# A change to a kernel

A Trainium2 kernel in Tile. Each change is traced through the code before it is run; then its result is given, and at the end why.

## The inputs

From the reference program:

~~~python
D_MODEL = 1024
BATCH = 1
SEQ = 256
DEPTH = 2
GRID_W = 64
Q_BLOCK = 128
ROPE_THETA = 10000.0
EPS = 1e-6
D_FF = 2816
GQA_HEADS = 8
GQA_KV_HEADS = 2
GQA_HEAD_DIM = 64
SC_WIDTH = 512
SC_KERNEL = 3
MLA_HEADS = 8
MLA_Q_LORA = 384
MLA_KV_LORA = 256
MLA_NOPE = 64
MLA_ROPE = 32
MLA_V = 64
LRU_WIDTH = 512
LRU_BLOCKS = 8
LRU_BLOCK_W = LRU_WIDTH // LRU_BLOCKS
LRU_CONV = 4
LRU_C = 8.0
N_BRANCH = 4
BRANCH_W = 512
IN_SIZES = (
    GQA_HEADS * GQA_HEAD_DIM,
    GQA_KV_HEADS * GQA_HEAD_DIM,
    GQA_KV_HEADS * GQA_HEAD_DIM,
    3 * SC_WIDTH,
    MLA_Q_LORA,
    MLA_KV_LORA,
    MLA_ROPE,
    2 * LRU_WIDTH,
    N_BRANCH * D_MODEL,
)
IN_TOTAL = sum(IN_SIZES)
kernel_name = "hybrid_gqa_shortconv_mla_rglru_macaron_encoder"
~~~

The reference program's inputs, by name, type and shape:

~~~text
x: float32 [1, 256, 1024]
ffn1_norm: float32 [2, 1024]
ffn1_wi: float32 [2, 1024, 5632]
ffn1_wo: float32 [2, 2816, 1024]
mix_norm: float32 [2, 1024]
w_in: float32 [2, 1024, 8096]
gqa_q_norm: float32 [2, 64]
gqa_k_norm: float32 [2, 64]
sc_conv_w: float32 [2, 3, 512]
sc_conv_b: float32 [2, 512]
mla_qa_norm: float32 [2, 384]
mla_wq_up: float32 [2, 384, 768]
mla_kva_norm: float32 [2, 256]
mla_wkv_up: float32 [2, 256, 1024]
mla_q_norm: float32 [2, 96]
mla_k_norm: float32 [2, 96]
lru_conv_w: float32 [2, 4, 512]
lru_conv_b: float32 [2, 512]
lru_wa: float32 [2, 2, 8, 64, 64]
lru_ba: float32 [2, 2, 512]
lru_wx: float32 [2, 2, 8, 64, 64]
lru_bx: float32 [2, 2, 512]
lru_lambda: float32 [2, 2, 512]
w_branch: float32 [2, 4, 512, 1024]
w_out: float32 [2, 1024, 1024]
ffn2_norm: float32 [2, 1024]
ffn2_wi: float32 [2, 1024, 5632]
ffn2_wo: float32 [2, 2816, 1024]
~~~

## The kernel

This version passes the check below.

~~~python
import math
from contextlib import ExitStack
import concourse.bass as bass
import concourse.tile as tile
from concourse import mybir
from concourse._compat import with_exitstack
F32 = mybir.dt.float32
F32R = mybir.dt.float32r
AF = mybir.ActivationFunctionType
ALU = mybir.AluOpType
AX = mybir.AxisListType
PSUM = bass.MemoryType.PSUM
DEPTH = 2
D = 1024
T = 256
P = 128
KT = D // P
DFF = 2816
KF = DFF // P
EPS = 1e-6
QL = 384
KVL = 256
HD = 64
MD = 96
C_QKV = 0
C_BG = 768
C_CG = 1280
C_XS = 1792
C_LAT = 2304
C_LG = 2976
C_XB = 3488
C_GATE = 4000
N_LAT = QL + KVL + 32
N_QKV = 768
NPAR = 91
O_N1, O_NM, O_N2 = 0, 8, 16
O_SCW, O_SCB = 24, 36
O_LCW, O_LCB = 40, 56
O_BA, O_BX, O_LAM = 60, 68, 76
O_QA, O_KVA, O_GQ, O_GK = 84, 87, 89, 90
NROW = 192
O_CT = 2 * NROW
O_CM = O_CT + 256
NTAB = O_CM + 128
MAXC = 2048
UNIT = 1024
FIRST = 7
EARLY = 10
LAG = 2
START = (0, -1, 1, 2, 3, -1, 4, 5, -1, 6, 7, -1, 10, 11, 12, -1, 13, 14, 15, 16, 17)
class Weights:
    AHEAD = 2
    def __init__(self, nc, flat=None, order=None, raw_pool=None, hi_pool=None, lo_pool=None):
        self.nc, self.flat = nc, flat
        self.raw_pool, self.hi_pool, self.lo_pool = raw_pool, hi_pool, lo_pool
        self.recording = order is None
        self.order = [] if self.recording else order
        self.chunks = [] if self.recording else chunks_of(order)
        self.spare = None
        self.ci, self.off, self.loaded, self.ready, self.now = 0, 0, [], [], []
    def load(self):
        if self.recording:
            return
        units = self.chunks[self.ci]
        cols = sum(p[4] for u in units for p in u)
        if self.ci < FIRST:
            raw = self.spare("raw")
        else:
            raw = self.raw_pool.tile([P, MAXC], F32, tag="raw", name="raw")
        src = self.flat[self.off : self.off + P * cols].rearrange("(p c) -> p c", p=P)
        self.nc.sync.dma_start(raw[:, :cols], src)
        self.off += P * cols
        self.ci += 1
        at = 0
        for u in units:
            self.loaded.append((u, raw, at))
            at += sum(p[4] for p in u)
    def split(self):
        if self.recording:
            return ()
        if not self.loaded:
            self.load()
        u, raw, at = self.loaded.pop(0)
        w = sum(p[4] for p in u)
        hi = self.hi_pool.tile([P, UNIT], F32R, tag="hi", name="hi")
        lo = self.lo_pool.tile([P, UNIT], F32R, tag="lo", name="lo")
        src = raw[:, at : at + w]
        a = self.nc.scalar.copy(hi[:, :w], src)
        b = self.nc.vector.tensor_tensor(lo[:, :w], src, hi[:, :w].bitcast(F32), op=ALU.subtract)
        out, o = [], 0
        for p in u:
            out.append((p, hi[:, o : o + p[4]], lo[:, o : o + p[4]]))
            o += p[4]
        self.ready.append(out)
        return a, b
    def next(self, *piece):
        if self.recording:
            self.order.append(piece)
            return Null(), Null()
        if not self.now:
            while len(self.ready) <= self.AHEAD and (self.loaded or self.ci < len(self.chunks)):
                self.split()
            self.now = self.ready.pop(0)
        p, hi, lo = self.now.pop(0)
        assert p == piece, (p, piece)
        return hi, lo
def chunks_of(order):
    units, cur, n = [], [], 0
    for p in order:
        if cur and n + p[4] > (UNIT if len(units) > 1 else 256 + 256 * len(units)):
            units.append(cur)
            cur, n = [], 0
        cur.append(p)
        n += p[4]
    units.append(cur)
    chunks, cur, n = [], [], 0
    for i, u in enumerate(units):
        w = sum(p[4] for p in u)
        if cur and (n + w > MAXC or i <= FIRST):
            chunks.append(cur)
            cur, n = [], 0
        cur.append(u)
        n += w
    chunks.append(cur)
    return chunks
class Null:
    def __getattr__(self, name):
        return self
    def __call__(self, *args, **kwargs):
        return self
    def __getitem__(self, key):
        return self
    def __enter__(self):
        return self
    def __exit__(self, *exc):
        return False
@with_exitstack
def hybrid_encoder(ctx: ExitStack, tc: tile.TileContext, xT, par, rows, ident_d, flat, out, order=None):
    nc = tc.nc
    A, V, G, TE = nc.scalar, nc.vector, nc.gpsimd, nc.tensor
    const = ctx.enter_context(tc.tile_pool(name="const", bufs=1))
    xp = ctx.enter_context(tc.tile_pool(name="xp", bufs=1))
    raw_pool = ctx.enter_context(tc.tile_pool(name="raw_pool", bufs=3))
    hi_pool = ctx.enter_context(tc.tile_pool(name="hi_pool", bufs=4))
    lo_pool = ctx.enter_context(tc.tile_pool(name="lo_pool", bufs=4))
    mp = ctx.enter_context(tc.tile_pool(name="mp", bufs=1))
    sp = ctx.enter_context(tc.tile_pool(name="sp", bufs=2))
    ps = ctx.enter_context(tc.tile_pool(name="ps", bufs=8, space=PSUM))
    W = Weights(nc, flat, order, raw_pool, hi_pool, lo_pool)
    def bank(name):
        return ps.tile([P, 512], F32, tag="ps", name=name)
    def m4(name, dt=F32, cols=1024):
        assert cols <= 1040
        return mp.tile([P, 1040], dt, tag="m4", name=name, bufs=16)[:, :cols]
    W.spare = m4
    def m3(name, dt=F32, cols=768):
        return mp.tile([P, 768], dt, tag="m3", name=name, bufs=10)[:, :cols]
    def t2k(name, dt=F32):
        return sp.tile([P, 512], dt, tag="t2k", name=name, bufs=10)
    def small(name, shape, bufs=2):
        return sp.tile(shape, F32, tag="s_" + name, name=name, bufs=bufs)
    def mm(out, lhs, rhs, start, stop):
        TE.matmul(out, lhs[0], rhs[0], start=start, stop=False)
        TE.matmul(out, lhs[0], rhs[1], start=False, stop=False)
        TE.matmul(out, lhs[1], rhs[0], start=False, stop=stop)
    def split(hi, lo, src, scale=None):
        if scale is None:
            a = A.copy(hi, src)
            b = V.tensor_tensor(lo, src, hi.bitcast(F32), op=ALU.subtract)
        else:
            a = A.activation(hi, src, AF.Copy, scale=scale)
            b = V.scalar_tensor_tensor(lo, src, scale, hi.bitcast(F32), op0=ALU.mult, op1=ALU.subtract)
        return a, b
    ones = const.tile([P, 1], F32, name="ones")
    V.memset(ones, 1.0)
    warm = const.tile([P, 1], F32, name="warm")
    A.copy(warm, ones)
    prm = const.tile([P, DEPTH * NPAR], F32, name="prm")
    xg = xp.tile([P, KT + KT * T], F32, name="xg")
    gains, x = xg[:, :KT], xg[:, KT:].rearrange("p (k t) -> p k t", t=T)
    cuts = [0] + [KT + k * T for k in (2, 4, 6, 8)]
    for a, b in zip(cuts, cuts[1:]):
        nc.sync.dma_start(xg[:, a:b], xT[:, a:b])
        W.load()
    for _ in range(EARLY - 4):
        W.load()
    ident = const.tile([P, P], F32, name="ident")
    tab = const.tile([P, NTAB], F32, name="tab")
    for dst, src in ((ident, ident_d), (prm, par), (tab, rows)):
        tc.keep_in_program_order(nc.sync.dma_start(dst, src))
    def col(l, o, n=1):
        if l == 0 and o + n <= KT:
            return gains[:, o : o + n]
        return prm[:, l * NPAR + o : l * NPAR + o + n]
    mhalf = const.tile([P, 32], F32, name="mhalf")
    V.memset(mhalf, -0.5)
    chp = const.tile([P, DEPTH, 8], F32, name="chp")
    chn = const.tile([P, DEPTH, 8], F32, name="chn")
    hba = const.tile([P, DEPTH, 16], F32, name="hba")
    gqk = const.tile([P, DEPTH], F32, name="gqk")
    def prepare_parameters():
        lam = small("lam", [P, DEPTH, 8], 1)
        z = small("lz", [P, DEPTH, 8], 1)
        s = small("ls", [P, DEPTH, 8], 1)
        s2 = small("ls2", [P, DEPTH, 8], 1)
        acc = small("lacc", [P, DEPTH, 8], 1)
        eb = small("leb", [P, DEPTH, 8], 1)
        for l in range(DEPTH):
            V.tensor_copy(lam[:, l, :], col(l, O_LAM, 8))
            V.tensor_scalar(hba[:, l, :], col(l, O_BA, 16), 0.5, None, op0=ALU.mult)
            V.tensor_tensor(gqk[:, l : l + 1], col(l, O_GQ), col(l, O_GK), op=ALU.mult)
        V.memset(eb, math.e)
        V.scalar_tensor_tensor(acc, lam, -1.0, lam, op0=ALU.mult, op1=ALU.min)
        G.tensor_tensor(z, eb, acc, op=ALU.pow)
        G.tensor_scalar(s, z, 2.0, None, op0=ALU.add)
        V.reciprocal(s, s)
        G.tensor_tensor(s, s, z, op=ALU.mult)
        G.tensor_tensor(s2, s, s, op=ALU.mult)
        G.tensor_scalar(acc, s2, 1.0 / 17, 1.0 / 15, op0=ALU.mult, op1=ALU.add)
        for n in (13, 11, 9, 7, 5, 3, 1):
            G.tensor_tensor(acc, acc, s2, op=ALU.mult)
            G.tensor_scalar(acc, acc, 1.0 / n, None, op0=ALU.add)
        G.tensor_tensor(acc, acc, s, op=ALU.mult)
        V.tensor_scalar(s2, lam, -1.0, 0.0, op0=ALU.mult, op1=ALU.max)
        V.scalar_tensor_tensor(acc, acc, 2.0, s2, op0=ALU.mult, op1=ALU.add)
        V.tensor_scalar(chp, acc, 2.0, None, op0=ALU.mult)
        V.tensor_scalar(chn, acc, -4.0, None, op0=ALU.mult)
    ct = tab[:, O_CT : O_CT + 256].rearrange("p (s b d) -> p s b d", s=2, b=2)
    cm = tab[:, O_CM : O_CM + 128].rearrange("p (s b d) -> p s b d", s=2, b=2)
    def rope_tables(l):
        out = []
        for name, base, o, d in (("gq", ct, 0, 64), ("gk", ct, 64, 64), ("mq", cm, 128, 32), ("mk", cm, 160, 32)):
            g = tab[:, l * NROW + o : l * NROW + o + d]
            cg = sp.tile([P, 2, d], F32, tag="cg" + name, name="cg" + name, bufs=1)
            sg = sp.tile([P, 2, d], F32, tag="sg" + name, name="sg" + name, bufs=1)
            q = d // 4
            for b in range(2):
                G.tensor_tensor(cg[:, b, :], base[:, 0, b, :], g, op=ALU.mult)
                s4 = base[:, 1, b, :].rearrange("p (r h e) -> p r h e", r=2, h=2)
                o4 = sg[:, b, :].rearrange("p (r h e) -> p r h e", r=2, h=2)
                g4 = g.rearrange("p (r h e) -> p r h e", r=2, h=2)
                for h in range(2):
                    G.tensor_tensor(o4[:, :, h, :], s4[:, :, h, :], g4[:, :, 1 - h, :], op=ALU.mult)
            out.append((cg, sg))
        return out
    def rope_swap(tmp, src, tabs, b, heads, d):
        q = d // 4
        t5, s5 = (t.rearrange("p h (r s e) -> p h r s e", r=2, s=2) for t in (tmp, src))
        g4 = tabs[1][:, b, :].rearrange("p (r s e) -> p r s e", r=2, s=2)
        for s in range(2):
            G.tensor_tensor(
                t5[:, :, :, s, :], s5[:, :, :, 1 - s, :], g4[:, :, s, :].unsqueeze(1).to_broadcast([P, heads, 2, q]), op=ALU.mult
            )
    def rope_cos(dst, src, tabs, b, heads, d):
        V.tensor_tensor(dst, src, tabs[0][:, b, :].unsqueeze(1).to_broadcast([P, heads, d]), op=ALU.mult)
    class Norm:
        def __init__(self, l, gcol):
            self.l, self.gcol, self.first = l, gcol, l == 0 and gcol == O_N1
            self.hi = [m4("xh", F32R).rearrange("p (k t) -> p k t", t=T) for _ in range(2)]
            self.lo = [m4("xl", F32R).rearrange("p (k t) -> p k t", t=T) for _ in range(2)]
            self.acc, self.squared = small("acc", [P, T]), 0
            self.pairs = [(self.hi[k // 4][:, k % 4, :], self.lo[k // 4][:, k % 4, :]) for k in range(KT)]
        def add(self, k):
            return split(*self.pairs[k], x[:, k, :], scale=col(self.l, self.gcol + k))
        def square(self, k):
            if self.first and k % 4 == 0:
                self.sq = m4("sq")
            sq = self.acc if k == 0 else self.sq[:, k % 4 * T : (k % 4 + 1) * T] if self.first else small("sq", [P, T])
            done = [A.square(sq, x[:, k, :])]
            if k > 0:
                done.append(V.tensor_tensor(self.acc, self.acc, sq, op=ALU.add))
            self.squared = k + 1
            return done
        def scale(self):
            for k in range(self.squared, KT):
                self.square(k)
            pr = bank("pr")
            for b in range(2):
                TE.matmul(pr[:, b : b + 1], self.acc[:, b * P : (b + 1) * P], ones, start=True, stop=True)
            ms = small("ms", [P, 2])
            V.tensor_scalar(ms, pr[:, 0:2], 1.0 / D, EPS, op0=ALU.mult, op1=ALU.add)
            self.rt = small("rt", [P, 2])
            G.tensor_tensor(self.rt, ms, mhalf[:, 0:2], op=ALU.pow)
        def scale_rows(self):
            pb = bank("pb")
            for b in range(2):
                TE.matmul(
                    pb[:, b * P : (b + 1) * P],
                    self.rt[:, b : b + 1].to_broadcast([P, P]),
                    ident,
                    start=True,
                    stop=True,
                )
            self.rr = small("rr", [P, T])
            A.copy(self.rr, pb[:, :T])
    def group(dst, name, l, kts, c0, pairs):
        for i, k in enumerate(kts):
            mm(dst, W.next(name, l, k, c0, P), pairs[i], i == 0, i == len(kts) - 1)
    def groups(dsts, name, l, kts, c0s, pairs, late):
        cut = len(kts) - late
        for part in (range(cut), range(cut, len(kts))):
            for dst, c0 in zip(dsts, c0s):
                for i in part:
                    mm(dst, W.next(name, l, kts[i], c0, P), pairs[i], i == 0, i == len(kts) - 1)
    def ffn(l, wi, wo, nrm, nxt):
        hs, ts, hh = [], {}, []
        def gates(c, done=0):
            for j in range(done, 2):
                group(ts["g", c][:, j * T : (j + 1) * T], wi, l, range(KT), (2 * c + j) * P, nrm.pairs)
        def ups(c, done=0):
            for j in range(done, 2):
                group(ts["u", c][:, j * T : (j + 1) * T], wi, l, range(KT), DFF + (2 * c + j) * P, nrm.pairs)
        def scaled(name, c):
            t = t2k(name)
            rr2 = nrm.rr.unsqueeze(1).to_broadcast([P, 2, T])
            V.tensor_tensor(
                t.rearrange("p (j t) -> p j t", t=T), ts.pop((name, c)).rearrange("p (j t) -> p j t", t=T), rr2, op=ALU.mult
            )
            return t
        def silu(c):
            t = scaled("g", c)
            s = ts["s", c] = t2k("s")
            A.activation(s, t, AF.Silu)
        def hidden(c):
            u = scaled("u", c)
            V.tensor_tensor(u, u, ts.pop(("s", c)), op=ALU.mult)
            if c % 2 == 0:
                hh.append((m4("hh", F32R), m4("hl", F32R)))
            o = (c % 2) * 512
            split(*(h[:, o : o + 512] for h in hh[-1]), u)
            for j in range(2):
                hs.append(tuple(h[:, o + j * T : o + (j + 1) * T] for h in hh[-1]))
        for c in range(KF // 2):
            ts["g", c], ts["u", c] = bank("pg"), bank("pu")
            if c == 0:
                groups((ts["g", 0][:, 0:T], ts["u", 0][:, 0:T]), wi, l, range(KT), (0, DFF), nrm.pairs, 2)
                gates(0, 1)
                nrm.scale()
                ups(0, 1)
                continue
            gates(c)
            if c == 1:
                nrm.scale_rows()
                silu(0)
                hidden(0)
            silu(c)
            ups(c)
            hidden(c)
        for n in range(KT):
            po = bank("po")[:, :T]
            group(po, wo, l, range(KF), n * P, hs)
            V.scalar_tensor_tensor(x[:, n, :], po, 0.5, x[:, n, :], op0=ALU.mult, op1=ALU.add)
            nxt(n)
    def scores(lhs, rhs):
        pS = bank("pS").rearrange("p (b t) -> p b t", t=T)
        for b in range(2):
            mm(pS[:, b, :], tuple(a[:, b * P : (b + 1) * P] for a in lhs), rhs, True, True)
        return pS
    def stacked_scores(q, k):
        pS = bank("pS").rearrange("p (b t) -> p b t", t=T)
        for b in range(2):
            for i in range(2):
                TE.matmul(pS[:, b, :], q[:, b * P : (b + 1) * P], k[i], start=i == 0, stop=i == 1)
        return pS
    def exps(pS, scl):
        mx = small("mx", [P, 2], 3)
        V.tensor_reduce(mx, pS, axis=AX.X, op=ALU.max)
        nb = small("nb", [P, 2], 3)
        V.scalar_tensor_tensor(nb, mx, -1.0, scl, op0=ALU.mult, op1=ALU.mult)
        sm = small("sm", [P, 2], 3)
        pe = t2k("pe").rearrange("p (b t) -> p b t", t=T)
        for b in range(2):
            A.activation(
                pe[:, b, :], pS[:, b, :], AF.Exp, bias=nb[:, b : b + 1], scale=scl[:, b : b + 1], accum_out=sm[:, b : b + 1]
            )
        return pe, sm
    def normalise(pe, sm):
        V.reciprocal(sm, sm)
        for b in range(2):
            A.activation(pe[:, b, :], pe[:, b, :], AF.Copy, scale=sm[:, b : b + 1])
    def probs_t(pe):
        pT = bank("pT")
        p3 = pT.rearrange("p (k t) -> p k t", t=T)
        for kb in range(2):
            for b in range(2):
                TE.transpose(p3[:, kb, b * P : (b + 1) * P], pe[:, b, kb * P : (kb + 1) * P], ident)
        hi, lo = t2k("ph", F32R), t2k("pl", F32R)
        split(hi, lo, pT)
        return tuple(a.rearrange("p (k t) -> p k t", t=T) for a in (hi, lo))
    def mixer(l, nrm, tabs, nxt):
        def tok_group(c0, width, wname, pairs, kts):
            pb = [bank("pa")[:, :width] for _ in range(2)]
            for i, k in enumerate(kts):
                w = W.next(wname, l, k, c0, width)
                for b in range(2):
                    lhs = tuple(a[:, b * P : (b + 1) * P] for a in pairs[i])
                    mm(pb[b], lhs, w, i == 0, i == len(kts) - 1)
            return pb
        def evac(pb, outs, o, width, scaled=False):
            for b in range(2):
                if scaled:
                    A.activation(outs[b][:, o : o + width], pb[b], AF.Copy, scale=nrm.rt[:, b : b + 1])
                else:
                    A.copy(outs[b][:, o : o + width], pb[b])
        lat = [m3("lat", cols=N_LAT) for _ in range(2)]
        hl, hq = N_LAT // 2, N_QKV // 2
        pl0 = tok_group(C_LAT, hl, "w_in", nrm.pairs, range(KT))
        nrm.scale()
        pl1 = tok_group(C_LAT + hl, hl, "w_in", nrm.pairs, range(KT))
        nrm.scale_rows()
        A.activation(warm, nrm.rt[:, 0:1], AF.Exp, scale=-1.0)
        evac(pl0, lat, 0, hl, True)
        evac(pl1, lat, hl, hl, True)
        xnh = [m4("xnh", F32R).rearrange("p (k t) -> p k t", t=T) for _ in range(2)]
        xnl = [m4("xnl", F32R).rearrange("p (k t) -> p k t", t=T) for _ in range(2)]
        xn = [(xnh[k // 4][:, k % 4, :], xnl[k // 4][:, k % 4, :]) for k in range(KT)]
        def full_norm(k):
            t = small("xnt", [P, T])
            V.scalar_tensor_tensor(t, x[:, k, :], col(l, O_NM + k), nrm.rr, op0=ALU.mult, op1=ALU.mult)
            split(*xn[k], t)
        qkv = [m3("qkv", cols=N_QKV) for _ in range(2)]
        pq0 = tok_group(C_QKV, hq, "w_in", nrm.pairs, range(KT))
        for k in range(4):
            full_norm(k)
        evac(pq0, qkv, 0, hq, True)
        pq1 = tok_group(C_QKV + hq, hq, "w_in", nrm.pairs, range(KT))
        for k in range(4, KT):
            full_norm(k)
        evac(pq1, qkv, hq, hq, True)
        lss = small("lss", [P, 2, 2], 1)
        lrs = small("lrs", [P, 2, 2], 1)
        krss = small("krss", [P, 2], 1)
        spans = ((0, QL), (QL, KVL))
        def lat_norms():
            for b in range(2):
                for i, (o, w) in enumerate(spans):
                    junk = t2k("junk")
                    A.activation(junk[:, :w], lat[b][:, o : o + w], AF.Square, accum_out=lss[:, b, i : i + 1])
                junk = t2k("junk")
                A.activation(junk[:, :32], lat[b][:, QL + KVL : N_LAT], AF.Square, accum_out=krss[:, b : b + 1])
            for i, (o, w) in enumerate(spans):
                V.tensor_scalar(lss[:, :, i], lss[:, :, i], 1.0 / w, EPS, op0=ALU.mult, op1=ALU.add)
            G.tensor_tensor(
                lrs.rearrange("p a b -> p (a b)"), lss.rearrange("p a b -> p (a b)"), mhalf[:, 0:4], op=ALU.pow
            )
            V.tensor_scalar(krss, krss, 1.0 / MD, EPS, op0=ALU.mult, op1=ALU.add)
        def lat_scale():
            for b in range(2):
                for i, (o, w) in enumerate(spans):
                    A.activation(lat[b][:, o : o + w], lat[b][:, o : o + w], AF.Copy, scale=lrs[:, b, i : i + 1])
        latT = []
        def lat_transpose():
            q = [m3(n, F32R, 3 * T) for n in ("qlh", "qll")]
            kv = [m3(n, F32R, 2 * T) for n in ("kvh", "kvl")]
            for i in range(5):
                dst = tuple(a[:, i * T : (i + 1) * T] for a in q) if i < 3 else tuple(a[:, (i - 3) * T : (i - 2) * T] for a in kv)
                pt = bank("plT")[:, :T]
                for b in range(2):
                    TE.transpose(pt[:, b * P : (b + 1) * P], lat[b][:, i * P : (i + 1) * P], ident)
                split(*dst, pt, scale=col(l, O_QA + i))
                latT.append(dst)
        ssq = small("ssq", [P, 2, 10], 1)
        rsg = small("rsg", [P, 2, 10], 1)
        scg = small("scg", [P, 2, 8], 1)
        qk3 = [qkv[b][:, :640].rearrange("p (h d) -> p h d", d=HD) for b in range(2)]
        def gqa_norms():
            for b in range(2):
                sq = m3("sqg", cols=640)
                A.square(sq, qkv[b][:, :640])
                V.tensor_reduce(ssq[:, b, :], sq.rearrange("p (h d) -> p h d", d=HD), axis=AX.X, op=ALU.add)
            V.tensor_scalar(ssq, ssq, 1.0 / HD, EPS, op0=ALU.mult, op1=ALU.add)
            G.tensor_tensor(
                rsg.rearrange("p a b -> p (a b)"), ssq.rearrange("p a b -> p (a b)"), mhalf[:, 0:20], op=ALU.pow
            )
        rots = []
        twins = {}
        def gqa_rotate(b):
            if b == 0:
                V.tensor_scalar(scg, rsg[:, :, 0:8], HD**-0.5, None, op0=ALU.mult)
            r = m3("rot", cols=640).rearrange("p (h d) -> p h d", d=HD)
            tmp = m3("rtmp", cols=640).rearrange("p (h d) -> p h d", d=HD)
            rope_swap(tmp[:, 0:8, :], qk3[b][:, 0:8, :], tabs[0], b, 8, HD)
            rope_swap(tmp[:, 8:10, :], qk3[b][:, 8:10, :], tabs[1], b, 2, HD)
            rots.append((r, tmp))
        def gqa_rotated(b):
            r, tmp = rots[b]
            rope_cos(r[:, 0:8, :], qk3[b][:, 0:8, :], tabs[0], b, 8, HD)
            rope_cos(r[:, 8:10, :], qk3[b][:, 8:10, :], tabs[1], b, 2, HD)
            for v in range(2):
                qd = t2k("qd")
                a2, b2 = (t[:, 4 * v : 4 * v + 4, :].unsqueeze(2).to_broadcast([P, 4, 2, HD]) for t in (r, tmp))
                V.tensor_tensor(qd.rearrange("p (h w d) -> p h w d", w=2, d=HD), a2, b2, op=ALU.add)
                twins[b, v] = qd
            if b == 0:
                twins["k"] = t2k("kd")
            kr, kd = r[:, 8:10, :], twins["k"][:, b * 256 : b * 256 + 256].rearrange("p (v w d) -> p v w d", v=2, w=2)
            V.tensor_tensor(kr, kr, tmp[:, 8:10, :], op=ALU.add)
            for w in range(2):
                V.tensor_tensor(kd[:, :, w, :], kr, rsg[:, b, 8:10].unsqueeze(2).to_broadcast([P, 2, HD]), op=ALU.mult)
        gq = {}
        def twice(h, pt, o):
            for b in range(2):
                src = twins[b, h // 4] if h < 8 else twins["k"]
                at = (h % 4) * P if h < 8 else (2 * b + h - 8) * P
                TE.transpose(pt[:, o + b * P : o + (b + 1) * P], src[:, at : at + P], ident)
        def gqa_keys():
            k = m4("kT", F32R)
            gq["k"] = [(k[:, v * T : (v + 1) * T], k[:, 512 + v * T : 512 + (v + 1) * T]) for v in range(2)]
            pt = bank("pkT")
            for v in range(2):
                twice(8 + v, pt, v * T)
            split(k[:, :512], k[:, 512:], pt)
        def gqa_queries(v):
            gq["q", v] = q = m4("qT", F32R)
            for i in range(2):
                pt = bank("pqT")
                for j in range(2):
                    twice(4 * v + 2 * i + j, pt, j * T)
                sl = slice(512 * i, 512 * (i + 1))
                A.copy(q[:, sl], pt)
                lo = q[HD:P, sl]
                V.tensor_tensor(lo, pt[HD:P, :], lo.bitcast(F32), op=ALU.subtract)
        def gqa_values():
            gq["v"] = m3("vg", F32R, 512).rearrange("p (b v c) -> p b v c", b=2, v=2)
            for b in range(2):
                src = qkv[b][:, 640:768].rearrange("p (v d) -> p v d", d=HD)
                split(gq["v"][:, b, :, 0:HD], gq["v"][:, b, :, HD:P], src)
        lr = {}
        def lru_conv(p, pb):
            if p == 0:
                lr["pad"] = m4("xbp", cols=1036).rearrange("p (n t) -> p n t", t=259)
                G.memset(lr["pad"][:, :, 0:2], 0.0)
                G.memset(lr["pad"][:, :, 258:259], 0.0)
                lr["xc"] = m4("xc")
                lr["xch"], lr["xcl"] = m4("xch", F32R), m4("xcl", F32R)
            A.copy(lr["pad"][:, 2 * p : 2 * p + 2, 2:258], pb.rearrange("p (j t) -> p j t", t=T))
        def lru_taps(p):
            for n in (2 * p, 2 * p + 1):
                src = lr["pad"][:, n, :]
                acc = lr["xc"][:, n * T : (n + 1) * T]
                A.activation(acc, src[:, 0:T], AF.Identity, scale=col(l, O_LCW + n), bias=col(l, O_LCB + n))
                for tap in range(1, 4):
                    w = col(l, O_LCW + tap * 4 + n)
                    V.scalar_tensor_tensor(acc, src[:, tap : tap + T], w, acc, op0=ALU.mult, op1=ALU.add)
            sl = slice(512 * p, 512 * (p + 1))
            split(lr["xch"][:, sl], lr["xcl"][:, sl], lr["xc"][:, sl])
        def lru_gate(p, pb):
            if p == 0:
                lr["g"] = m4("lg")
            A.copy(lr["g"][:, 512 * p : 512 * (p + 1)], pb)
        def gelu_gate():
            lg = lr["g"]
            gl = lr["gelu"] = m4("gl")
            A.square(gl, lg)
            V.scalar_tensor_tensor(gl, gl, 1.0 / 0.044715, lg, op0=ALU.add, op1=ALU.mult)
        def gelu_tanh():
            lg, gl = lr["g"], lr["gelu"]
            A.activation(gl, gl, AF.Tanh, scale=0.044715 * math.sqrt(2.0 / math.pi))
            V.scalar_tensor_tensor(gl, gl, 1.0, lg, op0=ALU.add, op1=ALU.mult)
        th_r, th_i, dec = {}, {}, {}
        def lru_gates(d):
            if d == 0:
                lr["r"] = mp.tile([P, 2048], F32, tag="m8", name="thr", bufs=1)
            th_r[d], th_i[d] = lr["r"][:, 1024 * d : 1024 * (d + 1)], m4("thi")
            for dst, o in ((th_r[d], 0), (th_i[d], 8)):
                for p in range(2):
                    pb = bank("plru")
                    for j in range(2):
                        n = 2 * p + j
                        w = W.next("lru", l, 0, (d * 8 + o // 2 + n) * P, P)
                        xc = tuple(lr[a][:, n * T : (n + 1) * T] for a in ("xch", "xcl"))
                        mm(pb[:, j * T : (j + 1) * T], w, xc, True, True)
                    for j in range(2):
                        n = 2 * p + j
                        c = o + d * 4 + n
                        A.activation(
                            dst[:, n * T : (n + 1) * T], pb[:, j * T : (j + 1) * T], AF.Tanh, scale=0.5, bias=hba[:, l, c : c + 1]
                        )
        def lru_decay(d):
            dec[d] = m4("dec")
            for n in range(4):
                sl, c = slice(n * T, (n + 1) * T), slice(d * 4 + n, d * 4 + n + 1)
                A.activation(dec[d][:, sl], th_r[d][:, sl], AF.Exp, scale=chn[:, l, c], bias=chn[:, l, c])
                A.activation(th_r[d][:, sl], th_r[d][:, sl], AF.Tanh, scale=chp[:, l, c], bias=chp[:, l, c])
            V.scalar_tensor_tensor(th_i[d], th_i[d], 1.0, lr["xc"], op0=ALU.add, op1=ALU.mult)
        def lru_root():
            A.activation(lr["r"], lr["r"], AF.Sqrt, scale=0.0625)
            for d in range(2):
                V.scalar_tensor_tensor(th_r[d], dec[d], 1.0, th_r[d], op0=ALU.add, op1=ALU.mult)
                V.tensor_tensor(th_i[d], th_i[d], th_r[d], op=ALU.mult)
        def lru_scan(d):
            for n in range(4):
                sl = slice(n * T, (n + 1) * T)
                a1, b1, h1 = dec[d][:, sl], th_i[d][:, sl], th_r[d][:, sl]
                if d == 1:
                    a1, b1, h1 = (t[:, ::-1] for t in (a1, b1, h1))
                V.tensor_tensor_scan(h1, a1, b1, 0.0, op0=ALU.mult, op1=ALU.add)
        def lru_add():
            V.tensor_tensor(th_r[0], th_r[0], th_r[1], op=ALU.add)
            V.tensor_tensor(th_r[0], th_r[0], lr["gelu"], op=ALU.mult)
        def new_out(name):
            t = (m4(name + "h", F32R), m4(name + "l", F32R))
            br[name] = [tuple(a[:, k * T : (k + 1) * T] for a in t) for k in range(4)]
            return t
        br = {}
        def lru_out():
            od = new_out("od")
            for p in range(2):
                sl = slice(512 * p, 512 * (p + 1))
                split(od[0][:, sl], od[1][:, sl], th_r[0][:, sl])
        sc = {}
        def sc_c(p, pb):
            sc["c", p] = t2k("cgs")
            A.copy(sc["c", p], pb)
        def sc_x(p, pb):
            if p == 0:
                sc["z"] = m4("zc", cols=1032).rearrange("p (n t) -> p n t", t=258)
                G.memset(sc["z"][:, :, 0:1], 0.0)
                G.memset(sc["z"][:, :, 257:258], 0.0)
                sc["o"] = new_out("ob")
            cv = sc["v"] = t2k("cv")
            V.tensor_tensor(
                sc["z"][:, 2 * p : 2 * p + 2, 1:257],
                pb.rearrange("p (j t) -> p j t", t=T),
                sc["c", p].rearrange("p (j t) -> p j t", t=T),
                op=ALU.mult,
            )
            for j in range(2):
                n = 2 * p + j
                src = sc["z"][:, n, :]
                acc = cv[:, j * T : (j + 1) * T]
                A.activation(acc, src[:, 0:T], AF.Identity, scale=col(l, O_SCW + n), bias=col(l, O_SCB + n))
                for tap in range(1, 3):
                    w = col(l, O_SCW + tap * 4 + n)
                    V.scalar_tensor_tensor(acc, src[:, tap : tap + T], w, acc, op0=ALU.mult, op1=ALU.add)
        def sc_b(p, pb):
            sl = slice(512 * p, 512 * (p + 1))
            cv = sc["v"]
            V.tensor_tensor(cv, pb, cv, op=ALU.mult)
            split(sc["o"][0][:, sl], sc["o"][1][:, sl], cv)
        scm = small("scm", [P, 2, 8], 1)
        rsm = small("rsm", [P, 2, 2, 8], 1)
        qss = small("qss", [P, 2, 2, 8], 1)
        krt = [small("krt", [P, 1, 32]) for _ in range(2)]
        ml = {}
        def mla_up(i, name):
            w, ops = (384, latT[:3]) if name == "qup" else (512, latT[3:])
            if i == 0:
                if name == "qup":
                    ml["qm"] = [m3("qm", cols=768) for _ in range(2)]
                    ml["q3"] = [t.rearrange("p (h d) -> p h d", d=MD) for t in ml["qm"]]
                else:
                    ml["kvm"] = [m4("kvm") for _ in range(2)]
                    ml["kv3"] = [t.rearrange("p (h d) -> p h d", d=P) for t in ml["kvm"]]
            evac(tok_group(i * w, w, name, ops, range(len(ops))), ml["qm" if name == "qup" else "kvm"], i * w, w)
        def mla_rope_key():
            for b in range(2):
                kt = small("kt", [P, 1, 32])
                src = lat[b][:, QL + KVL : N_LAT].unsqueeze(1)
                rope_swap(kt, src, tabs[3], b, 1, 32)
                rope_cos(krt[b], src, tabs[3], b, 1, 32)
                V.tensor_tensor(krt[b], krt[b], kt, op=ALU.add)
        def mla_square(which):
            for b in range(2):
                if which == 0:
                    sq = m3("sqm", cols=768)
                    A.square(sq, ml["qm"][b])
                    sq = sq.rearrange("p (h d) -> p h d", d=MD)
                else:
                    sq = m3("sqm", cols=512).rearrange("p (h d) -> p h d", d=HD)
                    kn = ml["kv3"][b][:, :, 0:64]
                    A.square(sq, kn)
                ml["sq", b] = sq
        def mla_sum(which):
            for b in range(2):
                q = qss[:, which, b, :]
                V.tensor_reduce(q, ml["sq", b], axis=AX.X, op=ALU.add)
                V.tensor_scalar(q, q, 1.0 / MD, EPS if which == 0 else krss[:, b : b + 1], op0=ALU.mult, op1=ALU.add)
            G.tensor_tensor(
                rsm[:, which].rearrange("p b h -> p (b h)"),
                qss[:, which].rearrange("p b h -> p (b h)"),
                mhalf[:, 0:16],
                op=ALU.pow,
            )
        def mla_swap(b):
            qt = ml["qt", b] = small("qt", [P, 8, 32])
            rope_swap(qt, ml["q3"][b][:, :, 64:96], tabs[2], b, 8, 32)
        def mla_query(b):
            qr = ml["q3"][b][:, :, 64:96]
            rope_cos(qr, qr, tabs[2], b, 8, 32)
            V.tensor_tensor(qr, qr, ml["qt", b], op=ALU.add)
        def mla_key(b):
            if b == 0:
                V.tensor_scalar(scm, rsm[:, 0], MD**-0.5, None, op0=ALU.mult)
            k3 = ml["kc", b] = m3("kc", cols=768).rearrange("p (h d) -> p h d", d=MD)
            rk = rsm[:, 1, b, :].unsqueeze(2)
            V.tensor_tensor(k3[:, :, 0:64], ml["kv3"][b][:, :, 0:64], rk.to_broadcast([P, 8, HD]), op=ALU.mult)
            V.tensor_tensor(k3[:, :, 64:96], krt[b].to_broadcast([P, 8, 32]), rk.to_broadcast([P, 8, 32]), op=ALU.mult)
        def mla_values():
            for b in range(2):
                vm = ml["v", b] = m4("vm", F32R).rearrange("p (h c) -> p h c", c=P)
                split(vm[:, :, 0:HD], vm[:, :, HD:P], ml["kv3"][b][:, :, 64:128])
        def mla_transpose(g, which):
            scale = gqk[0:MD, l : l + 1] if which == 0 else None
            dst = ml["T", g, which] = (m4("mTh", F32R), m4("mTl", F32R))
            for i in range(2):
                pt = bank("pmT")
                for j in range(2):
                    for b in range(2):
                        o = j * T + b * P
                        src = ml["q3"][b] if which == 0 else ml["kc", b]
                        TE.transpose(pt[0:MD, o : o + P], src[:, 4 * g + 2 * i + j, :], ident)
                sl = slice(512 * i, 512 * (i + 1))
                split(dst[0][0:MD, sl], dst[1][0:MD, sl], pt[0:MD, :], scale=scale)
        mgp = {}
        th = {}
        def gate(b, p):
            def done(p, pb):
                th[b, p] = t2k("th")
                A.activation(th[b, p], pb, AF.Tanh, scale=0.5)
            return ("pgt", "w_in", C_GATE + b * D, p, range(KT), xn, done)
        def up(b, p, name):
            def done(p, pb):
                t = th.pop((b, p))
                if p not in mgp:
                    if p % 2 == 0:
                        mgp["t", p // 2] = m4("mg")
                    mgp[p] = mgp["t", p // 2][:, (p % 2) * 512 : (p % 2) * 512 + 512]
                    V.scalar_tensor_tensor(mgp[p], t, 1.0, pb, op0=ALU.add, op1=ALU.mult)
                else:
                    V.scalar_tensor_tensor(t, t, 1.0, pb, op0=ALU.add, op1=ALU.mult)
                    V.tensor_tensor(mgp[p], mgp[p], t, op=ALU.add)
            return ("pup", "wb", 0, p, [4 * b + k for k in range(4)], lambda: br[name], done)
        def proj(name, c0, p, done):
            return (name, "w_in", c0, p, range(KT), xn, done)
        def run(item):
            name, wname, c0, p, kts, pairs, done = item
            pairs = pairs() if callable(pairs) else pairs
            pb = bank(name)
            for j in range(2):
                group(pb[:, j * T : (j + 1) * T], wname, l, kts, c0 + (2 * p + j) * P, pairs)
                if j == 1:
                    done(p, pb)
                yield
        def call(f, *args):
            return lambda: f(*args)
        begun = []
        def halves(item, n):
            if item is not None:
                begun.append(run(item))
            g = begun[-1]
            return [lambda: next(g, None)] * n
        slots = [
            (None, [proj("pxb", C_XB, 0, lru_conv)], [lat_norms, gqa_norms, lat_scale]),
            (None, [proj("pxb", C_XB, 1, lru_conv)], [lat_transpose, call(gqa_rotate, 0), call(gqa_rotate, 1), call(lru_taps, 0)]),
            (None, [proj("pcg", C_CG, 0, sc_c)], [mla_rope_key, call(gqa_rotated, 0), call(gqa_rotated, 1)]),
            (None, [proj("pxs", C_XS, 0, sc_x)], [gqa_values, call(lru_taps, 1)]),
            (None, [proj("pbg", C_BG, 0, sc_b)], [gqa_keys, call(gqa_queries, 0)]),
            (None, [proj("plg", C_LG, 0, lru_gate)], [call(lru_gates, 0)]),
            (0, [proj("pcg", C_CG, 1, sc_c)], [call(lru_decay, 0)]),
            (1, [proj("pxs", C_XS, 1, sc_x)], [call(gqa_queries, 1)]),
            (2, [proj("pbg", C_BG, 1, sc_b)], [call(lru_gates, 1)]),
            (3, [proj("plg", C_LG, 1, lru_gate)], [call(lru_decay, 1)]),
            (4, [gate(1, 0), up(1, 0, "ob")], [gelu_gate]),
            (5, [gate(1, 1), up(1, 1, "ob")], []),
            (6, [gate(1, 2), call(mla_up, 0, "qup")], [gelu_tanh]),
            (7, [up(1, 2, "ob"), call(mla_up, 1, "qup"), call(mla_up, 0, "kvup")], []),
            (None, [gate(1, 3), up(1, 3, "ob"), call(mla_up, 1, "kvup")], [lru_root, call(mla_square, 0)]),
            (None, [gate(0, 0), gate(0, 1)], [call(mla_sum, 0), call(mla_swap, 0), call(mla_square, 1), call(lru_scan, 0)]),
            (None, [up(0, 0, "oa"), gate(0, 2)], [call(mla_sum, 1), call(mla_query, 0), call(mla_swap, 1), mla_values]),
            (None, [up(0, 1, "oa"), gate(0, 3)], [call(mla_query, 1), call(mla_key, 0), call(mla_key, 1), call(lru_scan, 1)]),
            (None, [up(0, 2, "oa"), gate(3, 0)], [call(mla_transpose, 0, 0), call(mla_transpose, 0, 1), lru_add]),
            (8, [gate(3, 1)], [lru_out]),
            (9, [up(0, 3, "oa"), *halves(gate(3, 2), 1)], []),
            (10, [*halves(None, 1), up(3, 0, "od")], [call(mla_transpose, 1, 0)]),
            (11, [gate(3, 3)], [call(mla_transpose, 1, 1)]),
            (12, [up(3, 1, "od"), *halves(gate(2, 0), 1)], []),
            (13, [*halves(None, 1), up(3, 2, "od")], []),
            (14, [gate(2, 1)], []),
            (15, [up(3, 3, "od"), *halves(gate(2, 2), 1)], []),
            (None, [*halves(None, 1), gate(2, 3)], []),
        ]
        outs = {}
        def head_scores(s):
            h = s % 8
            if s < 8:
                v, i = h // 4, h % 4
                q = gq["q", v][:, i * T : (i + 1) * T]
                return exps(stacked_scores(q, gq["k"][v]), scg[:, :, h])
            else:
                i = h % 4
                lhs, rhs = (tuple(a[0:MD, i * T : (i + 1) * T] for a in ml["T", h // 4, w]) for w in range(2))
                scl = scm
            return exps(scores(lhs, rhs), scl[:, :, h])
        def head_values(s, pT):
            h = s % 8
            e = h % 2
            name = ("oa", "oc")[s // 8]
            if h == 0:
                new_out(name)
            if e == 0:
                outs["p"], outs["o"] = bank("pov"), t2k("o")[:, :T]
            po, o = outs["p"][:, e * T : (e + 1) * T], outs["o"]
            for kb in range(2):
                lhs = gq["v"][:, kb, h // 4, :] if s < 8 else ml["v", kb][:, h, :]
                for part in range(2):
                    TE.matmul(po, lhs, pT[part][:, kb, :], start=kb + part == 0, stop=kb + part == 2)
            here, there = slice(64 * e, 64 * e + 64), slice(64 - 64 * e, P - 64 * e)
            A.copy(o[here], po[there])
            V.tensor_tensor(o[here], po[here], o[here], op=ALU.add)
            if e == 1:
                split(*br[name][h // 2], o)
        waiting = []
        for head, fill, side in slots:
            pT = None
            if waiting and (head is None or len(waiting) >= (LAG if head < 8 else 1)):
                done, pe = waiting.pop(0)
                pT = (done, probs_t(pe))
            cur = head_scores(head) if head is not None else None
            steps = []
            for it in fill:
                if isinstance(it, tuple):
                    g = run(it)
                    steps += [lambda g=g: next(g)] * 2
                else:
                    steps.append(it)
            if steps:
                steps[0]()
            if cur is not None:
                normalise(*cur)
                waiting.append((head, cur[0]))
            if pT is not None:
                head_values(*pT)
            for f in side:
                f()
            for f in steps[1:]:
                f()
        merged = []
        def merge(p):
            pb = bank("pup")
            for j in range(2):
                group(pb[:, j * T : (j + 1) * T], "wb", l, [8 + k for k in range(4)], (2 * p + j) * P, br["oc"])
            t, m = th[2, p], mgp[p]
            V.scalar_tensor_tensor(t, t, 1.0, pb, op0=ALU.add, op1=ALU.mult)
            V.tensor_tensor(m, m, t, op=ALU.add)
            if p % 2 == 0:
                merged.append((m4("mgh", F32R), m4("mgl", F32R)))
            split(*(a[:, p % 2 * 512 : p % 2 * 512 + 512] for a in merged[-1]), m, scale=0.5)
        for p in range(KT // 2):
            merge(p)
        merged = [tuple(a[:, (n % 4) * T : (n % 4 + 1) * T] for a in merged[n // 4]) for n in range(KT)]
        pws = [bank("pw")[:, :T] for _ in range(2)]
        groups(pws, "wout", l, range(KT), (0, P), merged, 2)
        for n in range(KT):
            if n < 2:
                pb = pws[n]
            else:
                pb = bank("pw")[:, :T]
                group(pb, "wout", l, range(KT), n * P, merged)
            V.tensor_tensor(x[:, n, :], pb, x[:, n, :], op=ALU.add)
            nxt(n)
    def start_norm(l, gcol):
        nrm = Norm(l, gcol)
        def step(n):
            nrm.add(n)
            nrm.square(n)
        return nrm, step
    nrm, _ = start_norm(0, O_N1)
    for step in START:
        pair = W.split() if step < 0 else nrm.add(step) if step < 10 else nrm.square(step - 10)
        for ins in pair:
            tc.keep_in_program_order(ins)
    for l in range(DEPTH):
        tabs = rope_tables(l)
        n2, step2 = start_norm(l, O_NM)
        ffn(l, "wi1", "wo1", nrm, step2)
        if l == 0:
            prepare_parameters()
        n3, step3 = start_norm(l, O_N2)
        mixer(l, n2, tabs, step3)
        if l + 1 < DEPTH:
            nrm, step = start_norm(l + 1, O_N1)
        else:
            def step(n):
                nc.sync.dma_start(out[:, n, :], x[:, n, :])
        ffn(l, "wi2", "wo2", n3, step)
    return W.order
def _rope_tables():
    import numpy as np
    t = np.arange(T)
    pos = {"r": (t // 64).astype(np.float32), "c": (t % 64).astype(np.float32)}
    tabs = []
    for d in (64, 32):
        half = d // 2
        inv = np.float32(10000.0) ** (-np.arange(0, half, 2, dtype=np.float32) / np.float32(half))
        cs, sn = [], []
        for a in ("r", "c"):
            ang = (pos[a][:, None] * inv[None, :]).astype(np.float64)
            cs += [np.cos(ang), np.cos(ang)]
            sn += [-np.sin(ang), np.sin(ang)]
        for m in (cs, sn):
            tabs.append(np.concatenate(m, 1).astype(np.float32).reshape(2, P, d).transpose(1, 0, 2).reshape(P, 2 * d))
    return np.concatenate(tabs, 1)
def kernel(**inputs):
    import numpy as np
    import concourse.bacc as _bacc
    from concourse.bass_utils import run_bass_kernel_spmd as _run
    g = {k: np.asarray(v) for k, v in inputs.items()}
    def cols(a):
        return np.ascontiguousarray(a.reshape(-1, P).T)
    par = []
    row = []
    one32 = np.ones(32, np.float32)
    pad = np.zeros(32, np.float32)
    for l in range(DEPTH):
        par += [cols(g[n][l]) for n in ("ffn1_norm", "mix_norm", "ffn2_norm", "sc_conv_w", "sc_conv_b")]
        par += [cols(g[n][l]) for n in ("lru_conv_w", "lru_conv_b", "lru_ba", "lru_bx", "lru_lambda")]
        par += [cols(g[n][l]) for n in ("mla_qa_norm", "mla_kva_norm")]
        for n in ("mla_q_norm", "mla_k_norm"):
            par.append(np.concatenate([g[n][l][:64], one32, pad])[:, None])
        row += [g["gqa_q_norm"][l], g["gqa_k_norm"][l], g["mla_q_norm"][l][64:], g["mla_k_norm"][l][64:]]
    par = np.concatenate(par, 1)
    rows = np.concatenate([np.broadcast_to(np.concatenate(row), (P, 2 * NROW)), _rope_tables()], 1)
    blk = np.zeros((DEPTH, P, 2, 2, 4, P), np.float32)
    for i, n in enumerate(("lru_wa", "lru_wx")):
        w = g[n].reshape(DEPTH, 2, 4, 2, 64, 64)
        for e in range(2):
            blk[:, e * 64 : e * 64 + 64, :, i, :, e * 64 : e * 64 + 64] = w[:, :, :, e].transpose(0, 3, 1, 2, 4)
    mats = {
        "wi1": g["ffn1_wi"],
        "wo1": g["ffn1_wo"],
        "wi2": g["ffn2_wi"],
        "wo2": g["ffn2_wo"],
        "w_in": g["w_in"],
        "qup": g["mla_wq_up"],
        "kvup": g["mla_wkv_up"],
        "wb": g["w_branch"].reshape(DEPTH, 4 * 512, D),
        "wout": g["w_out"],
        "lru": blk.reshape(DEPTH, P, 16 * P),
    }
    order = hybrid_encoder(Null(), *[Null()] * 6)
    chunks = chunks_of(order)
    flat = np.empty(sum(p[4] for c in chunks for u in c for p in u) * P, np.float32)
    at = 0
    for c in chunks:
        w = sum(p[4] for u in c for p in u)
        dst = flat[at : at + P * w].reshape(P, w)
        o = 0
        for u in c:
            for name, l, k, c0, n in u:
                dst[:, o : o + n] = mats[name][l][k * P : (k + 1) * P, c0 : c0 + n]
                o += n
        at += P * w
    arrays = {
        "xT": np.concatenate([par[:, :KT], g["x"][0].T.reshape(KT, P, T).transpose(1, 0, 2).reshape(P, -1)], 1),
        "par": par,
        "rows": rows,
        "ident": np.eye(P, dtype=np.float32),
        "weights": flat,
    }
    nc = _bacc.Bacc("TRN2", target_bir_lowering=False, num_devices=1)
    args = [nc.dram_tensor(n, a.shape, mybir.dt.from_np(a.dtype), kind="ExternalInput").ap() for n, a in arrays.items()]
    out = nc.dram_tensor("out", (P, KT, T), F32, kind="ExternalOutput").ap()
    with tile.TileContext(nc, schedule_with_timeline_sim=True) as tc:
        hybrid_encoder(tc, *args, out, order)
    r = _run(nc, [arrays], core_ids=[0])
    got = np.asarray(r.results[0]["out"])
    return np.ascontiguousarray(got.transpose(1, 0, 2).reshape(D, T).T)[None]
~~~

## The check

Each version is built for the chip and then run in the instruction-level simulator with its race detector on. The run must end, and the outputs must be finite and agree with the reference within bounds. A version can fail by a data race, a semaphore race, a deadlock, NaN or inf, wrong values, a read of memory that it has not written, or a refusal by the build. The simulator fills memory that was never written with NaN and refuses most reads of bytes that still belong to an earlier tile. Tile gives a tile its slot at its first write; tiles of one tag take their slots in the order in which the code first writes them, while other ready work may be reordered; a deadlock over slots is found when the kernel is built.

## Change 1, to the kernel above

~~~diff
--- before.py
+++ after.py
@@ -49,7 +49,7 @@
 LAG = 2
 START = (0, -1, 1, 2, 3, -1, 4, 5, -1, 6, 7, -1, 10, 11, 12, -1, 13, 14, 15, 16, 17)
 class Weights:
-    AHEAD = 2
+    AHEAD = 3
     def __init__(self, nc, flat=None, order=None, raw_pool=None, hi_pool=None, lo_pool=None):
         self.nc, self.flat = nc, flat
         self.raw_pool, self.hi_pool, self.lo_pool = raw_pool, hi_pool, lo_pool
@@ -141,8 +141,8 @@
     const = ctx.enter_context(tc.tile_pool(name="const", bufs=1))
     xp = ctx.enter_context(tc.tile_pool(name="xp", bufs=1))
     raw_pool = ctx.enter_context(tc.tile_pool(name="raw_pool", bufs=3))
-    hi_pool = ctx.enter_context(tc.tile_pool(name="hi_pool", bufs=4))
-    lo_pool = ctx.enter_context(tc.tile_pool(name="lo_pool", bufs=4))
+    hi_pool = ctx.enter_context(tc.tile_pool(name="hi_pool", bufs=5))
+    lo_pool = ctx.enter_context(tc.tile_pool(name="lo_pool", bufs=5))
     mp = ctx.enter_context(tc.tile_pool(name="mp", bufs=1))
     sp = ctx.enter_context(tc.tile_pool(name="sp", bufs=2))
     ps = ctx.enter_context(tc.tile_pool(name="ps", bufs=8, space=PSUM))
@@ -154,9 +154,9 @@
         return mp.tile([P, 1040], dt, tag="m4", name=name, bufs=16)[:, :cols]
     W.spare = m4
     def m3(name, dt=F32, cols=768):
-        return mp.tile([P, 768], dt, tag="m3", name=name, bufs=10)[:, :cols]
+        return mp.tile([P, 768], dt, tag="m3", name=name, bufs=8)[:, :cols]
     def t2k(name, dt=F32):
-        return sp.tile([P, 512], dt, tag="t2k", name=name, bufs=10)
+        return sp.tile([P, 512], dt, tag="t2k", name=name, bufs=9)
     def small(name, shape, bufs=2):
         return sp.tile(shape, F32, tag="s_" + name, name=name, bufs=bufs)
     def mm(out, lhs, rhs, start, stop):
~~~

### Trace

1. The hunks, in order.
- `AHEAD = 2` becomes 3: `Weights.next` keeps one more split unit ready.
- `hi_pool` and `lo_pool`, tags "hi" and "lo": 4 to 5 slots of 1024 fp32.
- Tag "m3": 10 to 8 slots of 768 fp32.
- Tag "t2k": 10 to 9 slots of 512 fp32.

2. Space. The new "hi" and "lo" slots add 4096 B each, so +8192 B per partition. "m3" gives back 2 × 3072 = 6144 B and "t2k" gives back 2048 B, so -8192 B. The net is 0, and space is no concern.

3. Read-ahead: can the deeper queue hold too many units? `while len(self.ready) <= self.AHEAD` splits up to 4 ready units and then pops one into `now`. That is one current unit plus 3 waiting; the next refill adds one, so 5 slots serve it, as 4 served AHEAD 2. `START` holds five -1 entries, so five units are split up front. All five now fit without waiting for a matmul. `load` is still called from `split` only when `loaded` is empty, so the order of raw chunks is unchanged. Closed.

4. "t2k" at 9. In slot entry 2 the side work writes qd(0,0), qd(0,1), kd, qd(1,0), qd(1,1), then `sc_c` writes cgs: 6 live. Entry 3 adds cv, first written after cgs has been read into z: still 6. `gqa_keys` frees kd and `gqa_queries(0)` frees two qd. Late in the mixer there are about three `th`, two pe, ph, pl and o: about 8. No overrun shows in these counts.

5. "m3" at 8. First writes in the mixer, by code order: lat0, lat1, qkv0, qkv1, then `sqg` twice in `gqa_norms`, each freed by its `V.tensor_reduce`. Then `lat_transpose` writes qlh, qll, kvh, kvl. Live after it: 2 lat + 2 qkv + 4 = 8, exactly full.

6. Next is `gqa_rotate(0)`. It calls `r = m3("rot", cols=640)` and `tmp = m3("rtmp", cols=640)`, but only tmp is written there, by `rope_swap` on GpSimd. The first write of r is `rope_cos(r[:, 0:8, :], ...)` in `gqa_rotated`. Since a slot is taken at the first write, the order is rtmp0, rtmp1, rot0, rot1, not the order of the calls.

7. Does rtmp0 already stick? It needs a slot while 8 are live. The lat tiles are last read in `mla_rope_key`, later in the code, through `src = lat[b][:, QL + KVL : N_LAT]`. That function writes only `kt` and `krt`, which are not "m3", so it is ready work that may move ahead. The lat tiles are then freed, and rtmp0 and rtmp1 take their two slots. This point can be passed.

8. Now rot0. Live: qkv0, qkv1, qlh, qll, kvh, kvl, rtmp0, rtmp1 = 8. Which can be freed without rot0?
- rtmp0 is read by `a2, b2` and `V.tensor_tensor(kr, kr, tmp[:, 8:10, :], ...)`, both combined with rot0. Not free.
- rtmp1 is read with rot1, which is first written after rot0. Not free.
- qkv0 is read by `rope_cos` into rot0. qkv1 is read into rot1, and both are also read into `vg`, a later "m3" tile. Not free.
- qlh and qll are read by the matmuls of `mla_up` with "qup", entries 6 and 7 of heads 2 and 3 (list positions 12 and 13). kvh and kvl are read by "kvup", later still.

9. Could the `mla_up` matmuls move ahead of rot0? Their outputs are `bank("pa")`, tag "ps". Tiles of that tag are first written in code order, and `gqa_keys` has `pt = bank("pkT")` earlier, written by `twice` from `twins["k"]`. That twin comes from `kr`, a slice of rot0. So a "pa" bank cannot get its slot before pkT, and pkT cannot be written before rot0.

The cycle is therefore: rot0 waits for a slot; the only releases outside the rotation need `mla_up`; `mla_up` waits behind pkT; pkT waits for rot0. Reordering other work does not open it.

10. The count against the passing constant: with 10 slots, qkv 2 + latent 4 + rtmp 2 + rot 2 = 10, which just fits once lat is gone. With 8, neither rot fits. The two figures agree.

11. Weighing. The read-ahead, space and "t2k" checks show no fault. The "m3" shortage is met in layer 0's mixer on every schedule, and a slot cycle is found when the kernel is built. No data is overwritten, because a tile waits for its slot rather than sharing it. The forecast is a deadlock over "m3" at the first write of rot0.

Verdict before the run: it deadlocks (chance of passing: 3 in 100).

### Result

The version deadlocked.

~~~text
DeadlockException: Deadlock detected!
Tile cggq_8286 (needed by I-8288, InstTensorTensor from kernel.py::238) is waiting for a slot of tag 'cggq' (without tag= or offset=, a tile's tag is its name) of pool 'sp' (bufs=1); all of that tag's slots are held by cggq_178.
Tile cggk_8294 (needed by I-8296, InstTensorTensor from kernel.py::238) is waiting for a slot of tag 'cggk' (without tag= or offset=, a tile's tag is its name) of pool 'sp' (bufs=1); all of that tag's slots are held by cggk_186.
Tile cgmq_8302 (needed by I-8304, InstTensorTensor from kernel.py::238) is waiting for a slot of tag 'cgmq' (without tag= or offset=, a tile's tag is its name) of pool 'sp' (bufs=1); all of that tag's slots are held by cgmq_194.
Tile sgmq_8303 (needed by I-8305, InstTensorTensor from kernel.py::243) is waiting for a slot of tag 'sgmq' (without tag= or offset=, a tile's tag is its name) of pool 'sp' (bufs=1); all of that tag's slots are held by sgmq_195.
Tile rot_2855 (needed by I-2947, InstTensorTensor from kernel.py::255) is waiting for a slot of tag 'm3' of pool 'mp' (bufs=8); all of that tag's slots are held by kvh_2827, kvl_2828, qkv_2513, qkv_2514, qlh_2825, qll_2826, rtmp_2856, rtmp_2862.
Tile hi_3213 (needed by I-3215, InstTensorCopy from kernel.py::88) is waiting for a slot of tag 'hi' (without tag= or offset=, a tile's tag is its name) of pool 'hi_pool' (bufs=5); all of that tag's slots are held by hi_3005, hi_3050, hi_3092, hi_3145, hi_3177.
Tile raw_3487 (needed by I-3488, InstDMACopy from kernel.py::71) is waiting for a slot of tag 'raw' (without tag= or offset=, a tile's tag is its name) of pool 'raw_pool' (bufs=3); all of that tag's slots are held by raw_3211, raw_3293, raw_3380.
If the tiles on a line above must be live at the same time, raise bufs= for their tag or give some of them another tag.
  line 964, in kernel: with tile.TileContext(nc, schedule_with_timeline_sim=True) as tc:
~~~

## Trying a fix

Steps 8 and 9 found it: `rot_2855` is their rot0, waiting on tag 'm3' (bufs=8) whose holders are their eight tiles, with `rtmp_2862` being rtmp1. A repair must finish `gqa_rotated(0)` before rtmp1 is written; restoring bufs=10 would spend space given to "hi" and "lo".

~~~diff
--- before.py
+++ after.py
@@ -753,6 +753,6 @@
         slots = [
             (None, [proj("pxb", C_XB, 0, lru_conv)], [lat_norms, gqa_norms, lat_scale]),
-            (None, [proj("pxb", C_XB, 1, lru_conv)], [lat_transpose, call(gqa_rotate, 0), call(gqa_rotate, 1), call(lru_taps, 0)]),
-            (None, [proj("pcg", C_CG, 0, sc_c)], [mla_rope_key, call(gqa_rotated, 0), call(gqa_rotated, 1)]),
+            (None, [proj("pxb", C_XB, 1, lru_conv)], [lat_transpose, mla_rope_key, call(gqa_rotate, 0), call(lru_taps, 0)]),
+            (None, [proj("pcg", C_CG, 0, sc_c)], [call(gqa_rotated, 0), call(gqa_rotate, 1), call(gqa_rotated, 1)]),
             (None, [proj("pxs", C_XS, 0, sc_x)], [gqa_values, call(lru_taps, 1)]),
             (None, [proj("pbg", C_BG, 0, sc_b)], [gqa_keys, call(gqa_queries, 0)]),
~~~

`mla_rope_key` now releases both lat tiles before rtmp0 needs a slot. Two qkv, four latent, rtmp0 and rot0 make eight; the pair is released before rtmp1 and rot1. Later, `vg`, four latent and two `qm` make seven. The "t2k" peak recounts to seven against nine, and space does not change. Weight order is untouched, since the moved functions take no weights. A shortage not counted here is the remaining risk, and a small one. Chance of passing: 91 in 100.

The patched version passed the check.

The run confirms that the two-line patch breaks the cycle with all of change 1 kept; it was not run on a chip. It cures the fault. Given up is the overlap of block 1's swap with block 0's rotation. "A repair must finish" is too strong: a ninth "m3" slot would also hold rot0. Moving `mla_rope_key` was not tested alone, and the failing build had already released lat.

## Why change 1 failed

The check's text gives the rule: a slot is taken at the first write, in code order within a tag. So a tile waiting for a slot needs a release from work that does not depend on it. With ten slots both rtmp and both rot fitted beside qkv and the latent tiles; that spare pair protected the two-block order. In the patched version one block's rtmp and rot are released for the next.

On a chip. The build stops while the instructions are being ordered, so no program exists and nothing reaches a chip.

The trace in hindsight. The forecast was right. Steps 6 to 9 decided it, and the run bears out their cycle.

Step 8 is false in "entries 6 and 7 of heads 2 and 3": the `mla_up` calls for "qup" stand in the entries of heads 6 and 7. Its bracketed list positions 12 and 13, counted from 0, are right, and the cycle does not depend on the slip.

The five -1 entries and the net space change of 0 recount. The patched version passes with 9 "t2k" slots and 5 "hi" and "lo" slots, so the conclusions of steps 3 and 4 hold; the "about 8" of step 4 recounts to 7.

To carry over. When a change lowers `bufs` on a shared tag, or moves a first write or a last use of its tiles, list its tiles by first write, not by the `tile()` call, and check that each tile waiting for a slot can get one from work that does not itself need that tile. Two-phase helpers whose tiles of both phases share one tag, and whose first phase is called for both blocks before either is finished, hold the first-phase tiles of both blocks at once.
